# A change to a kernel

A Trainium2 kernel in Tile. Each change is traced through the code before it is run; then its result is given, and at the end why.

## The inputs

From the reference program:

~~~python
D_MODEL = 1024
BATCH = 1
SEQ = 256
DEPTH = 4
N_MIXERS = 3
BLOCK = 128
N_BUCKETS = 32
MAX_DISTANCE = 128
N_BIAS_CH = 16
DA_HEADS = 8
DA_QK_DIM = 64
DA_V_DIM = 2 * DA_QK_DIM
SB_HEADS = 16
SB_DIM = D_MODEL // SB_HEADS
SW_Q_HEADS = 16
SW_KV_HEADS = 4
SW_DIM = 64
SW_WINDOW = 128
D_FF = 2752
CONV_W = 3
EPS = 1e-6
NEG = -1e30
N_A = (DEPTH + 2) // 3
N_B = (DEPTH + 1) // 3
N_C = DEPTH // 3
DEPTH_2 = 1
D_MIX = D_MODEL
N_ATTN_HEADS = 8
ATTN_HEAD_DIM = 64
D_ATTN = N_ATTN_HEADS * ATTN_HEAD_DIM
D_POOL = D_MIX - D_ATTN
POOL_WINDOWS = (2, 4, 8, 16)
N_POOL_GROUPS = len(POOL_WINDOWS)
POOL_GROUP_DIM = D_POOL // N_POOL_GROUPS
D_IN = 3 * D_ATTN + D_POOL
MOBA_BLOCK = 256
MOBA_TOPK = 3
Q_CHUNK = 32
N_MEM = 256
XA_HEADS = 4
XA_HEAD_DIM = D_MODEL // XA_HEADS
D_FF_2 = 2816
MACARON_WEIGHT = 0.5
RMS_EPS = 1e-6
_drawn_inputs = setup_inputs
def setup_inputs(seed=0):
    out = dict(first_inputs(seed))
    for name, value in second_inputs(seed + 1).items():
        if name != "x":
            out[name + "_2"] = value
    return out
def setup_inputs(seed=0):
    import zlib
    import numpy as np
    out = dict(_drawn_inputs(seed))
    spreads = {}
    factors = {'sw_sinks': 4.658}
    for name, (base, spread) in spreads.items():
        noise = np.random.default_rng([zlib.crc32(name.encode()), seed]).standard_normal(out[name].shape)
        drawn = base * np.exp(spread * noise) if base else spread * noise
        out[name] = __import__('jax').numpy.asarray(drawn.astype(out[name].dtype))
    for name, factor in factors.items():
        out[name] = (out[name] * factor).astype(out[name].dtype)
    return out
~~~

## The kernel

This version passes the check below. Parts that the changes do not touch are left out, as marked.

~~~python
import math
from contextlib import ExitStack, contextmanager
import numpy as np
import concourse.bacc as bacc
import concourse.bass as bass
import concourse.tile as tile
from concourse import bass_utils, mybir
F32 = mybir.dt.float32
F32R = mybir.dt.float32r
AF = mybir.ActivationFunctionType
OP = mybir.AluOpType
AX = mybir.AxisListType
PSUM = bass.MemoryType.PSUM
DRAM = bass.MemoryType.DRAM
P = 128
T = 256
D = 1024
KT = 8
DEPTH = 4
D_FF = 2752
D_FF2 = 2816
NEG = -1e30
EPS = 1e-6
N_UNITS = 564
N_CHUNKS = N_UNITS // 2
PLAN = [
# ... lines 27 to 34 left out
MIX_PLAN = dict(steps=(7, 13, 9, 7, 19, 1), last=(6, 17, 9, 10, 2, 7), norm="VVVV")
R_WAIT = (0, 4)
AHEAD = (3, 4, 4, 4)
XA_STEPS = (0, 13, 3, 6)
PACE = dict(mix=13, xa=8, ffn2=3)
NORM_AT = (24, 12, 16, 11)
V_AT = (6, 5, 4, 6)
POST_AT = (4, 3)
LAG = (9, 7, 8, 9)
WARM = 12
DIRECT_LAG = 7
GAINS = (
    ["attn_norm%d" % i for i in range(DEPTH)] + ["ffn_norm%d" % i for i in range(DEPTH)]
    + ["final_norm", "ffn1_pre_g_2", "ffn1_post_g_2", "mix_pre_g_2", "mix_post_g_2", "xa_pre_g_2",
       "mem_g_2", "xa_post_g_2", "ffn2_pre_g_2", "ffn2_post_g_2"]
)
GAIN_COL = {n: KT * i for i, n in enumerate(GAINS)}
SUBLN_COL = KT * len(GAINS)
PSCALE_COL = SUBLN_COL + 2
SINK_COL = PSCALE_COL + 4
CONV_COL = SINK_COL + 32
N_UP = 43
N_VEC = CONV_COL + DEPTH * 4 * N_UP
SW_HEADS = []
for _p in range(2):
    for _r in range(4):
        SW_HEADS.append((8 * _p + _r, 8 * _p + 4 + _r))
def up_cols(i):
    if i < 21:
        return [np.arange(128 * i, 128 * i + 128), np.arange(D_FF + 128 * i, D_FF + 128 * i + 128)]
    a = np.arange(128 * 21, D_FF)
    return [np.concatenate([a, D_FF + a])]
def t5_bucket(dist):
    d = np.maximum(dist, 0)
    large = 16 + (np.log(np.maximum(d, 1).astype(np.float32) / 16) / math.log(8.0) * 16).astype(np.int32)
    return np.where(d < 16, d, np.minimum(large, 31))
class Act:
    def __init__(self, hl, stacked=None):
        self.hl, self.h, self.l, self.done, self.stacked = hl, hl[:, 0], hl[:, 1], set(), stacked
class Net:
    def __init__(self, tc, ctx, A):
# ... lines 76 to 80 left out
        pool = lambda n, b, **k: ctx.enter_context(tc.tile_pool(name=n, bufs=b, **k))
        self.const = pool("const", 1)
        self.res = pool("res", 1)
        self.stage = pool("stage", 4)
        self.wsp = pool("wsp", 5)
        self.tmp = pool("tmp", 2)
        self.pu = pool("pu", 3, space=PSUM)
        self.psd = pool("psd", 5, space=PSUM)
# ... lines 89 to 99 left out
        self.bt_bufs = 3
        self.lag = LAG[0]
        self.v_at = 5
    def dma_to(self, c):
        while self.n_dma <= min(c, N_CHUNKS - 1):
            i = self.n_dma
            t = self.stage.tile([P, 2048], F32, tag="stage", name="stage")
# ... lines 107 to 113 left out
            else:
                n = 2 if i == 1 else 1
                for q in range(n):
                    qs = slice(q * 2048 // n, (q + 1) * 2048 // n)
                    self.nc.sync.dma_start(out=t[:, qs], in_=self.A["w"][i, :, qs])
                    if i == 1 and q == 0:
                        self.nc.sync.dma_start(out=self.x[:, 6:8], in_=self.A["xT"][:, 6:8])
            self.chunks[i] = t
            self.n_dma += 1
    def split_to(self, u):
        while self.n_split <= min(u, N_UNITS - 1):
            self.dma_to(self.n_split // 2 + 3)
            gen = self.split_next(1024, self.lag)
            self.spawn(gen, next(gen))
    def split_next(self, step, lag=0):
        nc = self.nc
        i = self.n_split
        src = self.chunks[i // 2][:, (i % 2) * 1024:(i % 2) * 1024 + 1024]
        hi = self.wsp.tile([P, 1024], F32R, tag="whi", name="whi")
        lo = self.wsp.tile([P, 1024], F32R, tag="wlo", name="wlo")
# ... lines 134 to 142 left out
    def take(self, n=1):
        u, o = divmod(self.pos, 8)
        assert o + n <= 8
        if o <= 4 < o + n or o == 4:
            self.split_to(u + self.AHEAD)
            self.wunits.pop(u - 1, None)
        self.pos += n
        hi, lo = self.wunits[u]
        return hi[:, o * 128:(o + n) * 128], lo[:, o * 128:(o + n) * 128]
    def wblock(self, name, idx, rows, cols):
        self.rec.append((name, idx, rows, cols))
        return self.take(1)
    def mm(self, out, lhsT, rhs, start, stop):
        self.nc.tensor.matmul(out, lhsT, rhs, start=start, stop=stop, skip_group_check=True)
    def fm(self, specs, act, kts, first=True, last=True, rows=None, wide=False):
        ah, al = act.h, act.l
        for kt in kts:
            rw = rows[kt] if rows is not None else np.arange(128 * kt, 128 * kt + 128)
            while kt not in act.done:
                self.tick(act)
            for out, name, idx, cols, clear in specs:
                hi, lo = self.wblock(name, idx, rw, cols)
                start, stop = first and clear and kt == kts[0], last and kt == kts[-1]
                if wide:
                    if kt == act.stacked:
                        self.mm(out[:, 0], hi, ah[:, kt], start, False)
                        self.mm(out[:, 0], lo, al[:, kt], False, stop)
                    else:
                        self.mm(out, hi, act.hl[:, :, kt], start, False)
                        self.mm(out[:, 0], lo, ah[:, kt], False, stop)
                else:
                    self.mm(out, hi, ah[:, kt], start, False)
                    self.mm(out, hi, al[:, kt], False, False)
                    self.mm(out, lo, ah[:, kt], False, stop)
                self.tick()
    def tm(self, outs, name, idx, cols, act):
        ah, al = act.h, act.l
        n = len(cols) // 128
        shared = n == 2
        for kt in range(KT):
# ... lines 183 to 191 left out
            self.tick()
    def spawn(self, gen, delay=0, act=None):
        self.side.append([self.pos + delay, gen, act])
    def tick(self, force=False):
        for item in list(self.side):
            if item in self.side and (force is True or item[0] <= self.pos or force and item[2] is force):
                try:
                    item[0] = self.pos + next(item[1])
                except StopIteration:
                    self.side.remove(item)
    def drain(self):
        while self.side:
            self.tick(True)
    def ubank(self):
        return self.pu.tile([P, 512], F32, tag="u", name="u")
    def sbank(self):
        return self.psd.tile([P, 512], F32, tag="s", name="s")
    def gain(self, name, j):
        c = GAIN_COL[name] + j
        return self.vec[:, c:c + 1]
    def pin(self):
        self.nc.scalar.preload_act_table_set("natural_log_exp_and_others")
    def zero(self, out):
        rows, n = out.shape[0], out.shape[-1]
        src = self.ones[P - rows:, 0:1].to_broadcast([rows, n])
        self.nc.scalar.activation(out, src, AF.Copy, scale=0.0)
    def exp_ln(self, out, in_, func, **kw):
        self.nc.scalar.activation(out, in_, func, **kw)
    def silu(self, out, in_):
        self.nc.scalar.activation(out, in_, AF.Silu)
    def new_act(self, tag="xt", pool=None):
        pool = pool or self.res
        return Act(pool.tile([P, 2, KT, T], F32R, tag=tag, name=tag))
    def scaled_split(self, act, j, src, gcol):
        nc = self.nc
        h, l = act.h, act.l
        act.done.add(j)
        nc.scalar.activation(h[:, j], src, AF.Copy, scale=gcol)
        nc.vector.scalar_tensor_tensor(l[:, j], src, gcol, h[:, j].bitcast(F32), op0=OP.mult, op1=OP.subtract)
    def sumsq(self, j, src, n=KT, scale=None, key="ss", late=False):
        nc = self.nc
        kw = {} if scale is None else {"scale": scale}
        if j == 0:
            self.acc[key] = self.tmp.tile([P, T], F32, tag="acc" + key, name="acc" + key, bufs=1)
            nc.scalar.activation(self.acc[key], src, AF.Square, **kw)
            return lambda: None
        sq = self.tmp.tile([P, T], F32, tag="sq", name="sq")
# ... lines 239 to 243 left out
        def add():
            nc.vector.tensor_tensor(self.acc[key], self.acc[key], sq, OP.add)
            self.summed[key] = j + 1
        return add
    def ones_sum(self, acc):
        ps = self.sbank()
        self.mm(ps[:, :T], self.ones, acc, True, self.late is None)
        if self.late is not None:
            self.mm(ps[:, :T], self.ones, self.late, False, True)
            self.late = None
        return ps[:, :T]
    def rsqrt_of(self, out, src, scale):
        nc = self.nc
        ln = self.tmp.tile([P, T], F32, tag="ln", name="ln", bufs=1)[:, 0:out.shape[-1]]
        self.exp_ln(ln, src, AF.Ln, scale=scale, bias=self.eps)
        self.exp_ln(out, ln, AF.Exp, scale=-0.5)
    def norm_r(self, key="ss"):
        r = self.tmp.tile([P, T], F32, tag="r", name="r")
        if key == "direct":
            self.rsqrt_of(r, self.total, 1.0 / D)
            return r
        assert self.summed.pop(key) == KT
        self.rsqrt_of(r, self.ones_sum(self.acc[key]), 1.0 / D)
        return r
    def start_norm(self, f=None, tok=False, delay=10, wait=0):
        self.r = self.rq = self.rtok = None
        def gen():
            while self.summed.get("ss") != KT:
                yield 1
            yield wait
            self.r = self.norm_r()
            if f is not None:
                self.rq = self.tmp.tile([P, T], F32, tag="rq", name="rq", bufs=1)
                self.nc.scalar.activation(self.rq, self.r, AF.Copy, scale=f)
            yield 8
            if tok:
                self.rtok = self.tok_r(self.r)
        self.spawn(gen(), delay)
    def start_direct(self):
        self.r = None
        def gen():
            while self.total is None:
                yield 1
            self.r = self.norm_r("direct")
        self.spawn(gen(), 8)
    def tok_r(self, r):
        ps = self.sbank()
        for t in range(2):
            self.nc.tensor.transpose(ps[:, 128 * t:128 * t + 128], r[:, 128 * t:128 * t + 128], self.ident)
        rt = self.tmp.tile([P, 2], F32, tag="rtok", name="rtok")
        self.nc.vector.tensor_copy(rt, ps[:, 0:T].rearrange("p (t c) -> p t c", t=2)[:, :, 0])
        return rt
    def feed(self, act, j, g, split=True):
        nc, src, gcol = self.nc, self.x[:, j], self.gain(g, j)
        nc.scalar.activation(act.h[:, j], src, AF.Copy, scale=gcol)
        add = self.sumsq(j, src)
        def low():
            nc.vector.scalar_tensor_tensor(act.l[:, j], src, gcol, act.h[:, j].bitcast(F32), op0=OP.mult,
                                           op1=OP.subtract)
            act.done.add(j)
            add()
            yield 0
        self.spawn(low(), 1, act)
    def out_proj(self, name, idx, act, rows, evac, order=tuple(range(KT))):
        cols = [np.arange(128 * c, 128 * c + 128) for c in range(KT)]
        banks = [self.ubank() for _ in range(3)]
        at = lambda c: banks[c // 2][:, (c % 2) * T:(c % 2) * T + T]
        def step(cs, i):
            self.fm([(at(c), name, idx, cols[c], c % 2 == 0) for c in cs], act, order[i:i + 1], i == 0, i == KT - 1,
                    rows=rows)
# ... lines 314 to 325 left out
    def residual_evac(self, act, g):
        def evac(c, ps):
            self.nc.vector.tensor_tensor(self.x[:, c], self.x[:, c], ps, OP.add)
            self.feed(act, c, g)
        return evac
    def copy(self, e, out, in_):
        if e == "A":
            self.nc.scalar.activation(out, in_, AF.Copy)
        else:
            self.nc.vector.tensor_copy(out, in_)
    def q_parts(self, pool, ps):
        q = self.scaled(pool, ps, self.rq, "q", 2)
        plan = self.plan
        qs = pool.tile([P, 2, T], F32R, tag="qs", name="qs")
        def gen():
            self.copy(plan["q_hi"], qs, q.unsqueeze(1).to_broadcast([P, 2, T]))
            yield plan["q"][1]
            for j in range(2):
                own, other = slice(64 * j, 64 * j + 64), slice(64 - 64 * j, 128 - 64 * j)
                nc = self.nc
                nc.vector.tensor_tensor(qs[other, j], q[own], qs[own, j].bitcast(F32), OP.subtract)
            self.made[id(qs)] = qs
        self.spawn(gen(), plan["q"][0])
        return qs
    def k_parts(self, pool, ps, tag="", bufs=2):
        k = self.scaled(pool, ps, self.r, "k", 2)
        plan = self.plan
        ks = pool.tile([P, 2, T], F32R, tag="ks" + tag, name="ks" + tag, bufs=bufs)
        kl = self.klow[self.n_klow % len(self.klow)]
        self.n_klow += 1
        def gen():
            self.copy(plan["k_hi"], ks, k.unsqueeze(1).to_broadcast([P, 2, T]))
            yield plan["k"][1]
            for j in range(2):
                own, other = slice(64 * j, 64 * j + 64), slice(64 - 64 * j, 128 - 64 * j)
                self.nc.vector.tensor_tensor(kl[own, j], k[own], ks[own, j].bitcast(F32), OP.subtract)
                self.copy(plan["k_lo"][j], ks[other, j], ks[own, j])
            self.made[id(ks)] = ks
        self.spawn(gen(), plan["k"][0])
        return ks, kl
    def parts_made(self, q, k):
        while id(q) not in self.made or id(k[0]) not in self.made:
            yield 1
    def head_product(self, out, j, q, queries, k, keys, keys_first=False):
        own = slice(64 * j, 64 * j + 64)
        if isinstance(k, tuple):
            ks, kl = k
            parts = [(q[:, j, queries], ks[:, j, keys]), (q[:, j, queries], kl[:, j, keys])]
        else:
            parts = [(q[own, queries], k[own, keys])]
        for n, (a, b) in enumerate(parts):
            if keys_first:
                a, b = b, a
            self.mm(out, a, b, n == 0, n == len(parts) - 1)
    def scores(self, pool, qT, kT, khalf, bt, init):
        nc = self.nc
        s = pool.tile([P, 2, 384], F32, tag="s", name="s")
        mx = pool.tile([P, 4], F32, tag="mx", name="mx")
# ... lines 384 to 394 left out
        nm = pool.tile([P, 4], F32, tag="nm", name="nm")
        sm = pool.tile([P, 4], F32, tag="sm", name="sm")
# ... lines 397 to 404 left out
    def transposed(self, pool, a, ps):
        for i, o in ((0, 0), (1, 128), (2, 256)):
            self.nc.tensor.transpose(ps[:, o:o + 128], a[:, o:o + 128], self.ident)
    def load_bias(self, pool, kind, chans):
        bt = pool.tile([P, 2, 256], F32, tag="bt", name="bt", bufs=self.bt_bufs)
        c0, c1 = chans
        if kind == "alibi":
            self.nc.sync.dma_start(out=bt, in_=self.A["alibi"][c0:c0 + 2].rearrange("h p c -> p h c"))
            return bt
        src = self.bt_d[kind]
        src = src[c0:c1 + 1:c1 - c0]
        self.nc.sync.dma_start(out=bt, in_=src.rearrange("h p c -> p h c"))
        return bt
    def da_head(self, pool, oT, h, slot, q, k, vget):
# ... lines 419 to 426 left out
        rs = pool.tile([P, 4], F32, tag="rs", name="rs")
        nc.vector.reciprocal(rs, sm)
        nc.vector.tensor_scalar(rs[:, 2:4], rs[:, 2:4], self.nlam[:, slot:slot + 1], None, op0=OP.mult)
        a = pool.tile([P, 384], F32, tag="a", name="a")
# ... lines 431 to 439 left out
        aT = pool.tile([P, 384], F32, tag="aT", name="aT")
# ... lines 441 to 449 left out
        sq = pool.tile([P, T], F32, tag="osq", name="osq")
# ... lines 451 to 455 left out
        ro = pool.tile([P, T], F32, tag="ro", name="ro")
        self.rsqrt_of(ro, ss, 1.0 / 128)
        yield steps[7]
        f = pool.tile([P, T], F32, tag="of", name="of")
# ... lines 460 to 465 left out
    def sb_block(self, pool, oT, b, q, k, vget):
        nc = self.nc
        steps = self.plan["last" if b == 7 else "steps"][1:]
        zm = pool.tile([P, 2, 384], F32, tag="s", name="zm")
        e = pool.tile([P, 2, 384], F32, tag="e", name="e")
        sp = pool.tile([P, 2, 384], F32, tag="sp", name="sp")
        sh = pool.tile([P, 2, 384], F32R, tag="sh", name="sh")
        sl = pool.tile([P, 2, 384], F32R, tag="sl", name="sl")
# ... lines 474 to 480 left out
        self.exp_ln(e, e, AF.Exp, scale=-1.0)
        self.exp_ln(e, e, AF.Ln, bias=1.0)
# ... lines 483 to 489 left out
        aT = pool.tile([P, 2, 384], F32, tag="aT2", name="aT2")
# ... lines 491 to 503 left out
    def pv_pair(self, oT, b, aT, vv, heads, wait):
        v, vo = vv
        po = self.sbank()
        for t, qs, ks in ((0, slice(0, 256), slice(0, 256)), (1, slice(128, 256), slice(256, 384))):
            for j in range(2):
                vs = slice(vo + 64 * heads[j], vo + 64 * heads[j] + 64)
                self.mm(po[64 * j:64 * j + 64, qs], v[:, t, vs], aT[:, j, ks], t == 0, t == 1)
        nc = self.nc
        nc.scalar.activation(oT.h[:, b], po[:, 0:T], AF.Copy)
        yield wait
        nc.vector.tensor_tensor(oT.l[:, b], po[:, 0:T], oT.h[:, b].bitcast(F32), OP.subtract)
        oT.done.add(b)
    def sm_block(self, pool, oT, b, q, k, vget, sinks, nxt, last):
# ... lines 517 to 527 left out
        if sinks is not None:
            es = pool.tile([P, 4], F32, tag="es", name="es")
# ... lines 530 to 534 left out
        rs = pool.tile([P, 4], F32, tag="rs", name="rs")
# ... lines 536 to 545 left out
        aT = pool.tile([P, 2, 384], F32, tag="aT2", name="aT2")
# ... lines 547 to 556 left out
    def scaled(self, pool, ps, r, tag, bufs=4):
        t = pool.tile([P, T], F32, tag=tag, name=tag, bufs=bufs)
        self.scaled_ins = self.nc.vector.tensor_tensor(t, ps, r, OP.mult).ins
        return t
    def v_unit(self, vs, i, pool, name, idx, c0, xt, bufs=2):
        bank = self.ubank()
        outs = [bank[:, 0:256], bank[:, 256:512]]
        self.tm(outs, name, idx, np.arange(c0, c0 + 256), xt)
        v = pool.tile([P, 2, 256], F32, tag="v", name="v", bufs=bufs)
        for t in range(2):
            self.nc.scalar.activation(v[:, t], outs[t], AF.Copy, scale=self.rtok[:, t:t + 1])
        def ready():
            vs[i] = v
            yield 0
        self.spawn(ready(), self.v_at)
    def wide_unit(self, bank, name, idx, cols, act, kts=tuple(range(KT)), rows=None):
        out = bank.rearrange("p (a t) -> p a t", a=2)
        self.fm([(out, name, idx, cols, True)], act, kts, rows=rows, wide=True)
        return out
    def unit(self, name, idx, cols, act, kts=tuple(range(KT)), rows=None):
        u = self.ubank()
        self.fm([(u[:, :T], name, idx, cols, True)], act, kts, rows=rows)
        return u[:, :T]
    def units(self, name, idx, cols, act, kts=tuple(range(KT)), rows=None):
        us = [self.ubank()[:, :T] for _ in cols]
        self.fm([(u, name, idx, c, True) for u, c in zip(us, cols)], act, kts, rows=rows)
        return us
    def attn_layer(self, layer, xt):
        nc = self.nc
        mixer, slot = layer % 3, layer // 3
        self.plan = PLAN[layer]
        self.v_at = V_AT[layer]
        self.lag = LAG[layer]
        self.AHEAD = AHEAD[layer]
        with ExitStack() as st:
            pool = st.enter_context(self.tc.tile_pool(name="attn%d" % layer, bufs=2))
            oT = self.new_act("o", st.enter_context(self.tc.tile_pool(name="attno%d" % layer, bufs=1)))
            name = ("da_w_qkv", "sb_w_qkv", "sw_w_qkv")[mixer]
            blk = lambda c: np.arange(c, c + 128)
            self.start_norm(0.125, True, NORM_AT[layer])
            if layer == 0:
                self.spawn(self.small_constants(), 30)
            vs = {}
            rows = None
            if mixer == 2:
                self.bts = {b: self.load_bias(pool, 1, SW_HEADS[b]) for b in range(2)}
                vget = lambda b: vs.get(0) and (vs[0], 128 * (b // 4))
                def nxt(b):
                    if b + 2 < 8:
                        self.bts[b + 2] = self.load_bias(pool, 1, SW_HEADS[b + 2])
                def block(b, ps):
                    q = self.q_parts(pool, ps)
                    sk = self.vec[:, SINK_COL + 4 * b:SINK_COL + 4 * b + 4]
                    plan = self.plan["last" if b == 7 else "steps"]
                    self.spawn(self.sm_block(pool, oT, b, q, kk[b // 4], vget, sk, nxt, b == 7), plan[0], oT)
                rows = [np.concatenate([np.arange(64 * h, 64 * h + 64) for h in SW_HEADS[b]]) for b in range(8)]
                k0, k1, q0 = self.units(name, slot, [blk(D), blk(D + 128), rows[0]], xt)
                kk = [self.k_parts(pool, k, str(i), 1) for i, k in enumerate((k0, k1))]
                block(0, q0)
                self.v_unit(vs, 0, pool, name, slot, D + 256, xt)
                for b in range(1, 8):
                    block(b, self.unit(name, slot, rows[b], xt))
            else:
                vget = lambda h: vs.get(h // 2) and (vs[h // 2], 128 * (h % 2))
                if layer == 0:
                    self.bts = {}
                    self.spawn(self.bias_tables(pool), 2)
                    banks = [self.ubank(), self.ubank()]
                    self.tm(banks, name, slot, np.arange(2 * D, 2 * D + 512), xt)
                    def first_v():
                        v = pool.tile([P, 2, 512], F32, tag="v0", name="v0", bufs=1)
                        for t in range(2):
                            nc.scalar.activation(v[:, t], banks[t], AF.Copy, scale=self.rtok[:, t:t + 1])
                        vs.update({i: v[:, :, 256 * i:256 * i + 256] for i in range(2)})
                        yield 0
                    self.spawn(first_v(), 11)
                elif mixer == 0:
                    self.bts = {h: self.load_bias(pool, 0, (2 * h, 2 * h + 1)) for h in range(2)}
                for h in range(8):
                    cols = [blk(128 * h), blk(D + 128 * h)]
                    if h == 0 and layer == 0:
                        b = self.ubank()
                        q, k = b[:, :T], b[:, T:]
                        self.fm([(q, name, slot, cols[0], True), (k, name, slot, cols[1], False)], xt, range(KT))
                        q, k = self.q_parts(pool, q), self.k_parts(pool, k)
                    elif h == 0:
                        q, k = self.units(name, slot, cols, xt)
                        q, k = self.q_parts(pool, q), self.k_parts(pool, k)
# ... lines 645 to 647 left out
                    head = self.da_head(pool, oT, h, slot, q, k, vget) if mixer == 0 else self.sb_block(
                        pool, oT, h, q, k, vget)
                    self.spawn(head, self.plan["last" if h == 7 else "steps"][0], oT)
                    if h // 2 not in vs and h in (0, 2, 4, 7):
                        self.v_unit(vs, h // 2, pool, name, slot, 2 * D + 128 * (h // 2 * 2), xt, 3)
            xf = self.new_act()
            self.out_proj("w_o", layer, oT, rows, self.residual_evac(xf, "ffn_norm%d" % layer))
        return xf
    def ffn_layer(self, layer, xf, nxt):
        nc = self.nc
        name = "ffn_w_up"
        cv = lambda i, part, tap: self.vec[:, CONV_COL + ((layer * 4 + tap) * N_UP + 2 * i + part):][:, 0:1]
        with ExitStack() as st:
            pool = st.enter_context(self.tc.tile_pool(name="ffn%d" % layer, bufs=2))
            gp = st.enter_context(self.tc.tile_pool(name="ffng%d" % layer, bufs=1))
            ga = Act(gp.tile([P, 2, 22, T], F32R, tag="ghl", name="ghl"), 21)
            gh, gl = ga.h, ga.l
            gz = gl[:, 21]
            self.zero(gz[64:])
            ub = [gp.tile([P, 2, 258], F32, tag="ub%d" % i, name="ub%d" % i) for i in range(3)]
            for t in ub:
                nc.gpsimd.memset(t[:, :, 0:2], 0.0)
            self.lag = 6
            self.AHEAD = 4
            self.start_norm(delay=27)
            order = [0, 21] + list(range(1, 21))
            lead = [up_cols(0), up_cols(21)]
            banks = [self.ubank(), self.ubank()]
            def gate(n, i, bank):
                np_ = len(up_cols(i))
                m = P if np_ == 2 else 64
                while self.r is None:
                    yield 1
                u = ub[n % 3]
                nc.vector.tensor_tensor(
                    u[:, 0:np_, 2:258], bank[:, 0:np_ * T].rearrange("p (a t) -> p a t", t=T),
                    self.r.unsqueeze(1).to_broadcast([P, np_, T]), OP.mult)
                yield 2
                y = pool.tile([P, 2, T], F32, tag="y", name="y")
                for p in range(np_):
                    nc.scalar.activation(y[:, p], u[:, p, 2:258], AF.Identity, scale=cv(i, p, 2), bias=cv(i, p, 3))
                def taps(p):
                    for tap in (1, 0):
                        nc.vector.scalar_tensor_tensor(y[:, p], u[:, p, tap:tap + T], cv(i, p, tap), y[:, p],
                                                       op0=OP.mult, op1=OP.add)
                yield 2
                taps(0)
                yield 1
                gs = pool.tile([P, T], F32, tag="gs", name="gs")
                self.silu(gs[:m], y[:m, 0])
                if np_ == 2:
                    taps(1)
                yield 4
                g = pool.tile([P, T], F32, tag="g", name="g")
                if np_ == 2:
                    nc.vector.tensor_tensor(g, gs, y[:, 1], OP.mult)
                else:
                    nc.scalar.activation(g[:64], y[64:128, 0], AF.Copy)
                    nc.vector.tensor_tensor(g[:64], gs[:64], g[:64], OP.mult)
                nc.scalar.activation(gh[:m, i], g[:m], AF.Copy)
                if np_ == 1:
                    nc.scalar.activation(gz[:64], g[:64], AF.Copy)
                if n == 21:
                    self.pin()
                yield 4
                low = gl[:, i] if np_ == 2 else gh[64:, i]
                nc.vector.tensor_tensor(low, g[:m], gh[:m, i].bitcast(F32), OP.subtract)
                ga.done.add(i)
            def start(n, i, bank, delay=0):
                gen = gate(n, i, bank)
                self.spawn(gen, delay or next(gen), ga)
            self.fm([(b[:, p * T:p * T + T], name, layer, cols, p == 0)
                     for b, parts in zip(banks, lead) for p, cols in enumerate(parts)], xf, range(KT))
            for n, i in enumerate(order):
                if n >= 2:
                    bank = self.ubank()
                    for p, cols in enumerate(up_cols(i)):
                        self.fm([(bank[:, p * T:p * T + T], name, layer, cols, True)], xf, range(KT))
                    start(n, i, bank)
                else:
                    start(n, i, banks[n], 8 * n)
            xn = self.new_act()
            rows = [np.arange(128 * kt, 128 * kt + 128) for kt in range(21)]
            rows.append(np.tile(np.arange(128 * 21, D_FF), 2))
            def after(c, ps):
                for n in range(2):
                    nc.vector.tensor_tensor(self.x[:, c], self.x[:, c], ps[:, n], OP.add)
                nxt(xn, c)
            self.down("ffn_w_down", layer, ga, order, after, rows)
            self.lag = 4
        return xn
    def down(self, name, idx, act, order, after, rows=None):
        cols = [np.arange(128 * c, 128 * c + 128) for c in range(KT)]
        outs = [self.ubank().rearrange("p (a t) -> p a t", a=2) for _ in range(2)]
        self.fm([(out, name, idx, c, True) for out, c in zip(outs, cols)], act, order, rows=rows, wide=True)
        for c in range(2):
            after(c, outs[c])
        for c in range(2, KT):
            after(c, self.wide_unit(self.ubank(), name, idx, cols[c], act, order, rows))
    def swiglu(self, tag, xt, rget, down):
        nc = self.nc
        with ExitStack() as st:
            pool = st.enter_context(self.tc.tile_pool(name=tag, bufs=2))
            gp = st.enter_context(self.tc.tile_pool(name=tag + "g", bufs=1))
            ga = Act(gp.tile([P, 2, 22, T], F32R, tag="ghl", name="ghl"))
            gh, gl = ga.h, ga.l
            self.lag = 6
            rget()
            names = ["%s_%s_2" % (tag, w) for w in ("w_gate", "w_up")]
            blk = lambda i: np.arange(128 * i, 128 * i + 128)
            pair = lambda: [b.rearrange("p (a t) -> p a t", a=2) for b in (self.ubank(), self.sbank())]
            def gate(i, outs):
                u = pool.tile([P, 2, T], F32, tag="u", name="u")
                for p in range(2):
                    nc.scalar.activation(u[:, p], outs[p][:, 1], AF.Copy)
                yield 1
                for p in range(2):
                    nc.vector.tensor_tensor(u[:, p], outs[p][:, 0], u[:, p], OP.add)
                while self.r is None:
                    yield 1
                nc.vector.tensor_tensor(u, u, self.r.unsqueeze(1).to_broadcast([P, 2, T]), OP.mult)
                yield 3
                gs = pool.tile([P, T], F32, tag="gs", name="gs")
                self.silu(gs, u[:, 0])
                yield 3
                g = pool.tile([P, T], F32, tag="g", name="g")
                nc.vector.tensor_tensor(g, gs, u[:, 1], OP.mult)
                nc.scalar.activation(gh[:, i], g, AF.Copy)
                if i == 21:
                    self.pin()
                yield 3
                nc.vector.tensor_tensor(gl[:, i], g, gh[:, i].bitcast(F32), OP.subtract)
                ga.done.add(i)
            lead = [pair(), pair()]
            self.fm([(lead[i][p], names[p], 0, blk(i), True) for i in range(2) for p in range(2)], xt, range(KT),
                    wide=True)
            for i in range(22):
                if i < 2:
                    self.spawn(gate(i, lead[i]), 7 * i, ga)
                else:
                    outs = pair()
                    for p in range(2):
                        self.fm([(outs[p], names[p], 0, blk(i), True)], xt, range(KT), wide=True)
                    gen = gate(i, outs)
                    self.spawn(gen, next(gen), ga)
            down(ga)
            self.lag = 4
    def wide_evac(self, evac):
        def after(c, ps):
            t = self.tmp.tile([P, T], F32, tag="ln", name="ln", bufs=1)
            self.nc.scalar.activation(t, ps[:, 1], AF.Copy)
            self.nc.vector.tensor_tensor(t, ps[:, 0], t, OP.add)
            evac(c, t)
        return after
    def post_evac(self, gcol, late=False):
        def after(c, ps):
            add = self.sumsq(c, ps, key="post", late=late)
            self.nc.scalar.activation(self.f[:, c], ps, AF.Copy, scale=gcol(c))
            add()
        return after
    def post_apply(self, act, g, pace, direct=False):
        nc = self.nc
        if direct:
            total = self.sbank()[:, 0:T]
            warm = self.sbank()
        r = self.norm_r("post")
        if direct:
            for _ in range(WARM):
                self.mm(warm[:, 0:P], self.ones_r, self.ones_r, True, True)
        yield 2
        def apply(c):
            nc.vector.tensor_tensor(self.f[:, c], self.f[:, c], r, OP.mult)
            nc.vector.tensor_tensor(self.x[:, c], self.x[:, c], self.f[:, c], OP.add)
# ... lines 821 to 829 left out
    def direct_feed(self, act, c, g, total):
        nc = self.nc
        self.scaled_split(act, c, self.x[:, c], self.gain(g, c))
        sq = self.tmp.tile([P, T], F32, tag="sq", name="sq")
        nc.scalar.activation(sq, self.x[:, c], AF.Square)
        def add():
            self.mm(total, self.ones, sq, c == 0, c == KT - 1)
            if c == KT - 1:
                self.total = total
            yield 0
        self.spawn(add(), DIRECT_LAG)
# ... lines 841 to 853 left out
    def finish(self, act, out):
        nc = self.nc
        y = self.x.rearrange("p c t -> p (c t)").rearrange("p (t d) -> p t d", t=2)
        ss = self.fp.tile([P, 2, 2], F32, tag="fss", name="fss")
        st = self.fp.tile([P, 2], F32, tag="fst", name="fst")
        ah, al = act.h, act.l
        name = "ffn2_w_down_2"
        def product(bank, t, kt, parts):
            hi, lo = parts
            ts = slice(128 * t, 128 * t + 128)
            self.mm(bank, ah[:, kt, ts], hi, kt == 0, False)
            self.mm(bank, al[:, kt, ts], hi, False, False)
            self.mm(bank, ah[:, kt, ts], lo, False, kt == 21)
        def evac(bank, t, h):
            sq = self.fp.tile([P, 512], F32, tag="fsq", name="fsq")
            nc.scalar.activation(sq, bank, AF.Square, accum_out=ss[:, t, h:h + 1])
            if h == 1:
                r = st[:, t:t + 1]
                nc.vector.tensor_tensor(r, ss[:, t, 0:1], ss[:, t, 1:2], OP.add)
                self.rsqrt_of(r, r, 1.0 / D)
            cs = slice(512 * h, 512 * h + 512)
            nc.vector.scalar_tensor_tensor(y[:, t, cs], bank, 0.5, self.grow[:, cs], op0=OP.mult, op1=OP.mult)
        def last(t):
            r = st[:, t:t + 1]
            a, x = y[:, t], self.xk[:, t]
            nc.scalar.activation(a[:, 0:256], a[:, 0:256], AF.Copy, scale=r)
            nc.gpsimd.tensor_tensor(a[:, 0:256], a[:, 0:256], x[:, 0:256], OP.add)
            for c0, c1 in ((256, 640), (640, 1024)):
                nc.vector.scalar_tensor_tensor(a[:, c0:c1], a[:, c0:c1], r, x[:, c0:c1], op0=OP.mult, op1=OP.add)
                nc.sync.dma_start(out=out[t, :, c0:c1], in_=a[:, c0:c1])
            (nc.scalar if t else nc.sync).dma_start(out=out[t, :, 0:256], in_=a[:, 0:256])
# ... lines 885 to 911 left out
                    def rmem():
                        self.rmem = self.norm_r("mem")
                        yield 6
                        self.rmtok = self.tok_r(self.rmem)
# ... lines 916 to 926 left out
    def pool_group(self, pool, oT, g, ps):
        nc = self.nc
        p = pool.tile([P, 272], F32, tag="pp", name="pp")
        nc.gpsimd.memset(p[:, 0:16], 0.0)
        nc.vector.tensor_tensor(p[:, 16:272], ps, self.r, OP.mult)
        ic = pool.tile([P, T], F32, tag="ic", name="ic", bufs=1)
# ... lines 933 to 935 left out
        for i in range(g + 1):
            sh = 1 << i
            dst = pool.tile([P, 272], F32, tag="ps%d" % (i % 2), name="ps%d" % (i % 2), bufs=1)
# ... lines 939 to 941 left out
        d = pool.tile([P, T], F32, tag="pd", name="pd", bufs=1)
# ... lines 943 to 955 left out
        def nxt(b):
            if b + 2 < 4:
                self.bts[b + 2] = self.load_bias(pool, "alibi", (2 * b + 4, 2 * b + 5))
# ... lines 959 to 973 left out
    def xa_head(self, pool, oT, h, q):
# ... lines 975 to 980 left out
        mx = pool.tile([P, 4], F32, tag="mx", name="mx")
        sm = pool.tile([P, 4], F32, tag="sm", name="sm")
        rs = pool.tile([P, 4], F32, tag="rs", name="rs")
        s = pool.tile([P, 2, 256], F32, tag="s", name="s")
# ... lines 985 to 994 left out
        for kt in range(2):
# ... lines 996 to 998 left out
        aT = pool.tile([P, 2, 256], F32, tag="aT2", name="aT2")
# ... lines 1000 to 1012 left out
    def xa(self, xt, pool, oT):
        blk = lambda n: np.arange(128 * n, 128 * n + 128)
        for h in range(4):
            ps = self.units("xa_wq_2", 0, [blk(2 * h), blk(2 * h + 1)], xt)
            q = [self.scaled(pool, p, self.rq, "q", 5) for p in ps]
            self.spawn(self.xa_head(pool, oT, h, q), XA_STEPS[0], oT)
    def prelude(self, small):
        nc, A, c = self.nc, self.A, self.const
        tile_ = lambda n, s, d=F32: c.tile(s, d, name=n)
        self.x = self.res.tile([P, KT, T], F32, name="x")
        self.vec = tile_("vec", [P, N_VEC])
        self.oh = small.tile([32, 400], F32, name="oh")
        self.mk = small.tile([16, 2, 384], F32, name="mk")
        self.rv = small.tile([16, 2, 384], F32, name="rv")
        self.lamt = small.tile([64, 4, 2], F32, name="lamt")
        self.lprod = small.tile([64, 4], F32, name="lprod")
        self.tri = small.tile([P, P], F32, name="tri")
# ... lines 1030 to 1067 left out
    def bias_rows(self, pb):
        nc = self.nc
        self.rows_d = self.dram.tile([2, 16, 384], F32, name="rows_d")
        self.bt_d = self.dram.tile([2, 16, P, 256], F32, name="bt_d")
        nc.vector.tensor_tensor(self.rv[:, 0], pb[:16, 0:384], self.mk[:, 0], OP.add)
        nc.sync.dma_start(out=self.rows_d[0], in_=self.rv[:, 0])
        self.dma_to(3)
        self.toeplitz(0, 0, 4)
    def bias_tables(self, pool):
        self.bts[0] = self.load_bias(pool, 0, (0, 1))
        yield 16
        self.bts[1] = self.load_bias(pool, 0, (2, 3))
        self.toeplitz(0, 4, 8)
        yield 24
        self.toeplitz(0, 8, 16)
    def window_rows(self):
        self.nc.vector.tensor_tensor(self.rv[:, 1], self.rv[:, 0], self.mk[:, 1], OP.add)
        self.nc.sync.dma_start(out=self.rows_d[1], in_=self.rv[:, 1])
        self.toeplitz(1, 0, 16)
    def toeplitz(self, n, c0, c1):
        first = self.rows_d[n, c0]
        src = bass.AP(tensor=first.tensor, offset=first.offset + 127, ap=[[384, c1 - c0], [-1, P], [1, 256]])
        self.nc.sync.dma_start(out=self.bt_d[n, c0:c1], in_=src)
    def small_constants(self):
# ... lines 1092 to 1097 left out
        ls = self.tmp.tile([P, 4], F32, tag="ls", name="ls", bufs=1)
# ... lines 1099 to 1121 left out
    def final_feed(self, act, j):
        x = self.x[:, j]
        self.scaled_split(act, j, x, self.gfin[:, j:j + 1])
        self.sumsq(j, x)()
        self.sumsq(j, x, scale=self.gain("final_norm", j), key="fin")()
    def start_final(self):
        self.r = None
        self.spawn(self.final_r(), 10)
    def final_r(self):
# ... lines 1131 to 1133 left out
        t = self.tmp.tile([P, T], F32, tag="fin", name="fin", bufs=1)
        nc.vector.tensor_tensor(t, ss, r, OP.mult)
        nc.vector.tensor_tensor(t, t, r, OP.mult)
        rr = self.tmp.tile([P, T], F32, tag="rr", name="rr", bufs=1)
# ... lines 1138 to 1144 left out
    def run(self, out):
        with self.tc.manual_schedule(), ExitStack() as low:
            pool = low.enter_context(self.tc.tile_pool(name="low", bufs=1))
            self.klow = [pool.tile([P, 2, T], F32R, name="klow%d" % i) for i in range(2)]
            self.n_klow = 0
            with self.tc.tile_pool(name="small", bufs=1) as small:
                xt = self.prelude(small)
                xf = self.attn_layer(0, xt)
            self.body(xf, out, low)
    def body(self, xf, out, low):
        nc = self.nc
        def nxt_of(layer):
            if layer + 1 < DEPTH:
                return lambda act, c: self.feed(act, c, "attn_norm%d" % (layer + 1))
            return self.final_feed
        xt = self.ffn_layer(0, xf, nxt_of(0))
        for layer in range(1, DEPTH):
# ... lines 1162 to 1164 left out
        with ExitStack() as st:
            b2 = st.enter_context(self.tc.tile_pool(name="b2", bufs=1))
            self.f = b2.tile([P, KT, T], F32, name="f")
            mp = st.enter_context(self.tc.tile_pool(name="mt", bufs=1))
            self.mt = self.new_act("mt", mp)
            def load_mem():
                ms = {}
                for j in range(KT + 1):
                    if j < KT:
                        ms[j] = mp.tile([P, T], F32, tag="mem", name="mem", bufs=2)
                        nc.gpsimd.dma_start(out=ms[j], in_=self.A["memT"][:, j])
                    yield 12
                    if j:
                        m = ms.pop(j - 1)
                        self.scaled_split(self.mt, j - 1, m, self.gain("mem_g_2", j - 1))
                        self.sumsq(j - 1, m, key="mem")()
                    yield 4
# ... lines 1182 to 1185 left out
            with ExitStack() as s2:
                kv = s2.enter_context(self.tc.tile_pool(name="kv", bufs=1))
                self.mK = kv.tile([P, KT, T], F32, name="mK")
                self.mV = kv.tile([P, 2, D], F32, name="mV")
                xm = self.new_act()
                self.spawn(self.post_apply(xm, "mix_pre_g_2", PACE["mix"]), POST_AT[0], xm)
                self.start_norm(0.125, True, wait=R_WAIT[0])
                self.mem_units(0, 8)
                oT = self.new_act("o", kv)
                with self.tc.tile_pool(name="mix", bufs=2) as pool:
# ... lines 1196 to 1203 left out
                with self.tc.tile_pool(name="xa", bufs=2) as pool:
# ... lines 1205 to 1209 left out
            self.fp = st.enter_context(self.tc.tile_pool(name="fin", bufs=1))
            self.grow = self.fp.tile([P, D], F32, name="grow")
# ... lines 1212 to 1237 left out
def feature_major(a):
    return np.ascontiguousarray(a.reshape(T, KT, P).transpose(2, 1, 0))
def kernel(**inputs):
# ... lines 1241 to 1256 left out
    for layer in range(DEPTH):
# ... lines 1258 to 1269 left out
    A = {}
    for n, a in arrays.items():
        A[n] = nc.dram_tensor(n, a.shape, F32, kind="ExternalInput").ap()
    A["w"] = nc.dram_tensor("w", (N_CHUNKS, P, 2048), F32, kind="ExternalInput").ap()
    out = nc.dram_tensor("out", (2, P, D), F32, kind="ExternalOutput").ap()
# ... lines 1275 to 1278 left out
    for n, (name, idx, rows, cols) in enumerate(net.rec):
        c, o = divmod(n, 16)
        src = inputs[name][idx]
        part = src[rows] if rows[-1] - rows[0] != 127 else src[rows[0]:rows[0] + 128]
# ... lines 1283 to 1288 left out
~~~

## The check

Each version is built for the chip and then run in the instruction-level simulator with its race detector on. The run must end, and the outputs must be finite and agree with the reference within bounds. A version can fail by a data race, a semaphore race, a deadlock, NaN or inf, wrong values, a read of memory that it has not written, or a refusal by the build. The simulator fills memory that was never written with NaN and refuses most reads of bytes that still belong to an earlier tile. Tile gives a tile its slot at its first write; tiles of one tag take their slots in the order in which the code first writes them, while other ready work may be reordered; a deadlock over slots is found when the kernel is built.

## Change 1, to the kernel above

~~~diff
--- before.py
+++ after.py
@@ -42,6 +42,12 @@
 POST_AT = (4, 3)
 LAG = (9, 7, 8, 9)
 WARM = 12
+SWITCH = 30
+FFN_NORM = (6, 2, 4)
+WIDE = ((1,) * 22, (0,) * 22)
+FFN_STEPS = (2, 2, 2, 1, 4, 4, 0)
+FFN_LAG = 6
+FFN_R = 27
 DIRECT_LAG = 7
 GAINS = (
     ["attn_norm%d" % i for i in range(DEPTH)] + ["ffn_norm%d" % i for i in range(DEPTH)]
@@ -667,37 +673,46 @@
             ub = [gp.tile([P, 2, 258], F32, tag="ub%d" % i, name="ub%d" % i) for i in range(3)]
             for t in ub:
                 nc.gpsimd.memset(t[:, :, 0:2], 0.0)
-            self.lag = 6
+            self.lag = FFN_LAG
             self.AHEAD = 4
-            self.start_norm(delay=27)
+            self.start_norm(delay=FFN_R)
             order = [0, 21] + list(range(1, 21))
             lead = [up_cols(0), up_cols(21)]
-            banks = [self.ubank(), self.ubank()]
-            def gate(n, i, bank):
+            bank = lambda p: self.ubank() if p else self.sbank()
+            ys = {}
+            def part(n, i, p, out):
                 np_ = len(up_cols(i))
                 m = P if np_ == 2 else 64
-                while self.r is None:
-                    yield 1
                 u = ub[n % 3]
-                nc.vector.tensor_tensor(
-                    u[:, 0:np_, 2:258], bank[:, 0:np_ * T].rearrange("p (a t) -> p a t", t=T),
-                    self.r.unsqueeze(1).to_broadcast([P, np_, T]), OP.mult)
-                yield 2
-                y = pool.tile([P, 2, T], F32, tag="y", name="y")
-                for p in range(np_):
-                    nc.scalar.activation(y[:, p], u[:, p, 2:258], AF.Identity, scale=cv(i, p, 2), bias=cv(i, p, 3))
-                def taps(p):
-                    for tap in (1, 0):
-                        nc.vector.scalar_tensor_tensor(y[:, p], u[:, p, tap:tap + T], cv(i, p, tap), y[:, p],
-                                                       op0=OP.mult, op1=OP.add)
-                yield 2
-                taps(0)
-                yield 1
-                gs = pool.tile([P, T], F32, tag="gs", name="gs")
-                self.silu(gs[:m], y[:m, 0])
-                if np_ == 2:
-                    taps(1)
-                yield 4
+                wide = len(out.shape) == 3
+                if n <= SWITCH:
+                    while self.r is None:
+                        yield 1
+                    nc.vector.tensor_tensor(u[:, p, 2:258], out, self.r, OP.mult)
+                elif wide:
+                    nc.scalar.activation(u[:, p, 2:258], out[:, 1], AF.Copy)
+                    yield FFN_STEPS[0]
+                    nc.vector.tensor_tensor(u[:, p, 2:258], out[:, 0], u[:, p, 2:258], OP.add)
+                else:
+                    nc.scalar.activation(u[:, p, 2:258], out, AF.Copy)
+                yield FFN_STEPS[1]
+                if p == 0:
+                    ys[n] = pool.tile([P, 2, T], F32, tag="y", name="y")
+                y = ys[n][:, p]
+                nc.scalar.activation(y, u[:, p, 2:258], AF.Identity, scale=cv(i, p, 2), bias=cv(i, p, 3))
+                yield FFN_STEPS[2]
+                for tap in (1, 0):
+                    nc.vector.scalar_tensor_tensor(y, u[:, p, tap:tap + T], cv(i, p, tap), y, op0=OP.mult, op1=OP.add)
+                    if tap:
+                        yield FFN_STEPS[6]
+                if p == 0:
+                    yield FFN_STEPS[3]
+                    gs = ys[n, "s"] = pool.tile([P, T], F32, tag="gs", name="gs")
+                    self.silu(gs[:m], y[:m])
+                if p < np_ - 1:
+                    return
+                yield FFN_STEPS[4]
+                gs, y = ys.pop((n, "s")), ys.pop(n)
                 g = pool.tile([P, T], F32, tag="g", name="g")
                 if np_ == 2:
                     nc.vector.tensor_tensor(g, gs, y[:, 1], OP.mult)
@@ -709,23 +724,43 @@
                     nc.scalar.activation(gz[:64], g[:64], AF.Copy)
                 if n == 21:
                     self.pin()
-                yield 4
+                yield FFN_STEPS[5]
                 low = gl[:, i] if np_ == 2 else gh[64:, i]
                 nc.vector.tensor_tensor(low, g[:m], gh[:m, i].bitcast(F32), OP.subtract)
                 ga.done.add(i)
-            def start(n, i, bank, delay=0):
-                gen = gate(n, i, bank)
+            def start(n, i, p, out, delay=0):
+                gen = part(n, i, p, out)
                 self.spawn(gen, delay or next(gen), ga)
-            self.fm([(b[:, p * T:p * T + T], name, layer, cols, p == 0)
-                     for b, parts in zip(banks, lead) for p, cols in enumerate(parts)], xf, range(KT))
+            xs = self.new_act("xs", gp)
+            def normed_input():
+                while self.r is None:
+                    yield 1
+                yield FFN_NORM[0]
+                for kt in range(KT):
+                    g = self.gain("ffn_norm%d" % layer, kt)
+                    xr = self.tmp.tile([P, T], F32, tag="rq", name="xr", bufs=1)
+                    nc.vector.tensor_tensor(xr, self.x[:, kt], self.r, OP.mult)
+                    nc.scalar.activation(xs.h[:, kt], xr, AF.Copy, scale=g)
+                    yield FFN_NORM[1]
+                    nc.vector.scalar_tensor_tensor(xs.l[:, kt], xr, g, xs.h[:, kt].bitcast(F32), op0=OP.mult,
+                                                   op1=OP.subtract)
+                    xs.done.add(kt)
+                    del xr
+                    yield FFN_NORM[2]
+            self.spawn(normed_input(), 30, xs)
+            outs = [[bank(p)[:, 0:T] for p in range(len(parts))] for parts in lead]
+            self.fm([(o, name, layer, cols, True) for os, parts in zip(outs, lead) for o, cols in zip(os, parts)],
+                    xf, range(KT))
             for n, i in enumerate(order):
-                if n >= 2:
-                    bank = self.ubank()
-                    for p, cols in enumerate(up_cols(i)):
-                        self.fm([(bank[:, p * T:p * T + T], name, layer, cols, True)], xf, range(KT))
-                    start(n, i, bank)
-                else:
-                    start(n, i, banks[n], 8 * n)
+                for p, cols in enumerate(up_cols(i)):
+                    if n < 2:
+                        start(n, i, p, outs[n].pop(0), 8 * n + 3 * p)
+                        continue
+                    wide = n > SWITCH and WIDE[p][n]
+                    o = bank(p)
+                    o = o.rearrange("p (a t) -> p a t", a=2) if wide else o[:, 0:T]
+                    self.fm([(o, name, layer, cols, True)], xs if n > SWITCH else xf, range(KT), wide=wide)
+                    start(n, i, p, o)
             xn = self.new_act()
             rows = [np.arange(128 * kt, 128 * kt + 128) for kt in range(21)]
             rows.append(np.tile(np.arange(128 * 21, D_FF), 2))
~~~

### Trace

1. The diff, hunk by hunk.
   - Constants: `SWITCH = 30`, `FFN_NORM`, `WIDE`, `FFN_STEPS = (2, 2, 2, 1, 4, 4, 0)`, `FFN_LAG = 6` and `FFN_R = 27` are added.
   - `ffn_layer`: `gate`, one generator per unit, becomes `part`, one per half `p`. PSUM comes from tag `s` (five banks) for p = 0 and tag `u` (three) for p = 1. `ys` carries tiles of tags `y` and `gs` between the halves.
   - `xs`, [128, 2, 8, 256] F32R in `gp`, is added. `normed_input` fills it through `xr`, tag `rq`, bufs 1.
   - The lead product uses three banks instead of two. The unit loop now starts a half after each 8-block product.

2. Which branches run? `order` has 22 entries, so n is at most 21 and `n <= SWITCH` is always true. `wide = n > SWITCH and WIDE[p][n]` is False. Every product reads `xf`, and every half evacuates with `nc.vector.tensor_tensor(u[:, p, 2:258], out, self.r, OP.mult)`. Shapes are [128, 256] throughout, with one PSUM input, legal on VectorE. `xs` is written but feeds no product.

3. Space: does `xs` fit? It adds 2·8·256·4 = 16 KiB. The printed tiles during an FFN layer are roughly: stage 32, wsp 40, res 24, vec 3.4, klow 4, `ghl` 44, `ub` 6, `y`/`gs`/`g` 8 and tmp around 11 KiB, about 172, or 188 with `xs`. Some constants are left out, but the Trainium skill's SBUF page gives about 208 KiB usable, so no overflow is shown.

4. Could `normed_input` read stale names? Let S be `self.pos` when `start_norm` is called. The helper is due at S+30 and yields 6, then spends 2+4 positions on each of eight tiles, ending near S+84. The 43 products take 344 positions, so `down` changes `self.x` and `gp` closes long afterwards. `xr` is written by VectorE before its two readers, and both are emitted before the next `xr`. The previous `self.rq` is not read in the FFN. This place closes.

5. PSUM accumulation: each half's output now has its own bank, and `True` in every spec sets start at kt = 0. The PSUM page says that flag clears the whole bank over the written quadrants; no other open group lives there. The `s` tiles are, in order: n=0, n=1, n=2, `ones_sum`, n=3, all before anything needs a sixth. The n=0 bank is read at S+28, and the sixth tile is n=4 at S+56. Tag `u` holds one lead bank, and the next starts at S+32. PSUM closes.

6. When does each half run? The lead has 3 specs × 8 = 24 positions. Starting at S+24:
   - n=0 p=0 gets delay 0, so `next(gen)` runs and it polls.
   - n=0 p=1 gets delay 3, so it is due at S+27.
   - n=1 p=0 gets delay 8, so it is due at S+32.
   
   The n=2 p=0 product spans S+24 to S+32, ticking at every position. `start_norm` resumes at S+27, yields 0, and sets `self.r` at S+28; all eight squares are in, because `low` adds them in the same call as `act.done.add(j)`. It is earlier in `side` than the halves, so both n=0 halves multiply at S+28.

7. Does p=1 ever look up `ys[0]` too early? Both n=0 halves are due at S+30, and p=0 is earlier in `side`, so `ys[n] = pool.tile(...)` comes first. For n ≥ 2, p=1 starts 8 positions after p=0. No missing key.

8. Tag `y`: `pool` has bufs=2. The emission order for the first trips is:
   - S+30: `y`[0] is first written by ScalarE, in both halves.
   - S+32 and S+33: taps for n=0. At S+32 n=1 multiplies. Also at S+32, after its product, n=2 p=0 is started; `next(gen)` finds `self.r` set, multiplies, and yields 2.
   - S+34: n=0 p=0 emits `silu` and returns. n=1 writes `y`[1]. n=2 p=0 writes `y`[2], the third tile of a two-slot tag.
   
   Is either slot free by then?

9. Last readers: n=0 p=1 emits its second tap at S+33, then `yield FFN_STEPS[4]` = 4, so `nc.vector.tensor_tensor(g, gs, y[:, 1], OP.mult)` comes at S+37. n=1 emits taps at S+36 and S+37, `silu` at S+38, and its reads of `y` for `g` at S+42. Neither older tile has had its last access when `y`[2] is written at S+34.

10. Is that only a delay? ScalarE's write of `y`[2] waits for the release of `y`[0], which needs VectorE's multiply from S+37. `yield FFN_STEPS[2]` = 2 puts the first n=2 tap on VectorE at S+36; it reads and writes `y`[2], so it waits for ScalarE. The S+37 multiply is behind that tap. The Trainium skill's TensorE page gives ScalarE and VectorE strict FIFO queues. In emitted order the loop is: `y`[2] write → release of `y`[0] → S+37 multiply → S+36 tap → `y`[2] write. Releasing `y`[1] instead requires its ScalarE `silu` and `g[:64]` copy, behind the blocked write.

11. Did the earlier version avoid this? There the n=2 gate began only after both halves' products, at S+40, and wrote its `y` at S+42. The n=0 reader at S+37 already preceded it. The new half-start moves the write eight positions earlier, while the two lead units keep their times.

12. Can another order break the loop? The S+37 multiply does not use `y`[2]; a scheduler free to move it ahead of the S+36 tap would escape. `run` wraps everything in `self.tc.manual_schedule()`, which suggests the emitted order is kept, though its code is not shown. That is the remaining doubt.

13. Later trips: `y`[2] is last read at S+49 and `y`[3] first written at S+50, with `y`[0] and `y`[1] finished, so the steady state is sound. For `gs`, tile 0 is last read at S+37 and tile 2 first written at S+38. For `g`, tiles appear at S+37, S+42 and S+49, with tile 0 last read at S+41. `ub[n % 3]` keeps three buffers whose reuse comes 48 or so positions later. Only the head of tag `y` is in trouble.

14. Weighing: values, PSUM and `xs` close. The one fault is three live `y` tiles in two slots at S+34, with the freeing multiply queued behind a dependent of the blocked write. It recurs in every FFN layer and would be met in layer 0, when the build allots slots. The forecast is a slot deadlock, tempered by the chance that ready work is reordered around it.

Verdict before the run: it deadlocks (chance of passing: 27 in 100).

### Result

The version deadlocked.

~~~text
DeadlockException: Deadlock detected!
Tile y_1932 (needed by I-1933, InstActivation from kernel.py::702) is waiting for a slot of tag 'y' (without tag= or offset=, a tile's tag is its name) of pool 'ffn0' (bufs=2); all of that tag's slots are held by y_1905, y_1929.
Tile stage_2041 (needed by I-2042, InstDMACopy from kernel.py::124) is waiting for a slot of tag 'stage' (without tag= or offset=, a tile's tag is its name) of pool 'stage' (bufs=4); all of that tag's slots are held by stage_1737, stage_1797, stage_1857, stage_1945.
If the tiles on a line above must be live at the same time, raise bufs= for their tag or give some of them another tag.
  line 1310, in kernel: with tile.TileContext(nc) as tc, ExitStack() as ctx:
~~~

## Trying a fix

Steps 8 to 10 found this: y_1905 and y_1929 are `y`[0] and `y`[1], holding both slots of tag `y` in pool `ffn0`; y_1932, needed by I-1933, is `y`[2]. The stage_2041 line is likely a knock-on effect. A third `y` slot keeps the half-starts.

~~~diff
--- before.py
+++ after.py
@@ -698,5 +698,5 @@
                 yield FFN_STEPS[1]
                 if p == 0:
-                    ys[n] = pool.tile([P, 2, T], F32, tag="y", name="y")
+                    ys[n] = pool.tile([P, 2, T], F32, tag="y", name="y", bufs=3)
                 y = ys[n][:, p]
                 nc.scalar.activation(y, u[:, p, 2:258], AF.Identity, scale=cv(i, p, 2), bias=cv(i, p, 3))
~~~

With three slots `y`[2] is written at S+34 without a release. The fourth tile comes at S+50, after the last emitted reads of `y`[0] at S+37 and `y`[1] at S+42. Tags `gs` and `g` reuse a slot only after its last reader is emitted. The slot costs 2 KiB, about 190 in all by step 3's estimate. A separate stage fault or an unseen constant remains the risk. Chance of passing: 88 in 100.

The patched version passed the check.

The pass confirms the `y` cause and settles the try's "likely": `stage_2041` needed no repair of its own, so the separate stage fault that the try named as a risk did not appear. The patch cures the fault, keeps every half-start and gives up 2 KiB per partition; no other printed tag needs a further slot. The pass shows that the tiles fit, but not the total of about 190 KiB, which omits the left-out constants; the patched version was not run on a chip.

## Why change 1 failed

The deciding rule: when every slot of its tag is held, a tile gets one only after a holder's last access, and an access queued behind work that depends on the new tile's first write cannot run before that write. The slot part comes from the message, the queue part from the emitted order, which `self.tc.manual_schedule()` keeps on each engine. The earlier `gate` wrote the n=2 `y` at S+42, after both halves' products, which protected these lines.

On a chip. The build stops while the instructions are being ordered, so no program exists and nothing reaches a chip.

The trace in hindsight. Steps 8 to 10 decided it, and their positions hold on a recount.

Step 13 is false in "whose reuse comes 48 or so positions later": n=0 writes `ub[0]` at S+28 and n=3 at S+48, so 20; n=1 to n=4 is S+32 to S+64, so 32. From n=2 on it is 48. The last n=0 tap reads `ub[0]` at S+33, so nothing breaks.

Step 12's doubt is settled: nothing moved the S+37 multiply ahead. Step 11's conclusion holds, but "the two lead units keep their times" is not exact: the yield between the taps moves `silu` from S+33 to S+34 for n=0 and from S+37 to S+38 for n=1, and the n=1 read for `g` from S+41 to S+42. The deciding S+37 multiply of n=0 keeps its place.

The patched version passed with `gs` and `g` still at two slots, as step 13's counts allow.

To carry over. When a change moves first writes of a tag earlier or last reads later, as starting each half separately does here, count the tiles of that tag first written before the oldest one's last reader is emitted, at the head of the pipeline as well as in the steady state. If they exceed `bufs`, check whether the readers that could free a slot wait, through their queue or their data, on work that depends on the blocked first write.
